# A change to a kernel

A Trainium2 kernel in Tile. Each change is traced through the code before it is run; then its result is given, and at the end why.

## The inputs

From the reference program:

~~~python
D_MODEL = 1024
BATCH = 1
SEQ = 1024
DEPTH = 2
GRID_W = 64
CTX_LEN = 256
N_MIXERS = 2
EPS = 1e-6
RET_HEADS = 4
RET_DK = 256
RET_DV = 512
RET_QK = RET_HEADS * RET_DK
RET_V = RET_HEADS * RET_DV
RET_IN = 2 * RET_QK + 2 * RET_V
RET_CHUNK = 128
ROPE_BASE = 10000.0
LRU_WIDTH = 1280
LRU_BLOCKS = 10
LRU_BW = LRU_WIDTH // LRU_BLOCKS
CONV_W = 4
LRU_C = 8.0
N_RET = (DEPTH + 1) // 2
N_LRU = DEPTH // 2
kernel_name = "hybrid_retention_rglru_prefix_dit"
_drawn_inputs = setup_inputs
def setup_inputs(seed: int = 0) -> dict:
    key = jax.random.key(seed)
    ks = jax.random.split(key, 24)
    f32 = jnp.float32
    nrm = lambda k, shape, s: jax.random.normal(k, shape, f32) * s
    x = nrm(ks[0], (BATCH, SEQ, D_MODEL), 1.0)
    c = nrm(ks[1], (BATCH, D_MODEL), 1.0)
    ctx = nrm(ks[2], (BATCH, CTX_LEN, D_MODEL), 1.0)
    c_ctx = nrm(ks[3], (D_MODEL,), 1.0)
    mod_w = nrm(ks[4], (DEPTH, D_MODEL, 3 * D_MODEL), D_MODEL ** -0.5)
    mod_b = nrm(ks[5], (DEPTH, 3 * D_MODEL), 0.02)
    norm_pre = 1.0 + nrm(ks[6], (DEPTH, D_MODEL), 0.02)
    norm_post = 1.0 + nrm(ks[7], (DEPTH, D_MODEL), 0.02)
    ret_w_in = nrm(ks[8], (N_RET, D_MODEL, RET_IN), D_MODEL ** -0.5)
    base = jnp.log1p(-(2.0 ** (-5.0 - jnp.arange(RET_HEADS, dtype=f32))))
    ret_log_decay = base * (1.0 + nrm(ks[9], (N_RET, 2, RET_HEADS), 0.1))
    ret_gn = 1.0 + nrm(ks[10], (N_RET, RET_V), 0.02)
    ret_w_out = nrm(ks[11], (N_RET, RET_V, D_MODEL), RET_V ** -0.5)
    lru_w_in = nrm(ks[12], (N_LRU, D_MODEL, 2 * LRU_WIDTH), D_MODEL ** -0.5)
    lru_conv_w = nrm(ks[13], (N_LRU, CONV_W, LRU_WIDTH), CONV_W ** -0.5)
    lru_conv_b = nrm(ks[14], (N_LRU, LRU_WIDTH), 0.01)
    lru_w_a = nrm(ks[15], (N_LRU, 2, LRU_BLOCKS, LRU_BW, LRU_BW), LRU_BW ** -0.5)
    lru_b_a = nrm(ks[16], (N_LRU, 2, LRU_WIDTH), 0.01)
    lru_w_x = nrm(ks[17], (N_LRU, 2, LRU_BLOCKS, LRU_BW, LRU_BW), LRU_BW ** -0.5)
    lru_b_x = nrm(ks[18], (N_LRU, 2, LRU_WIDTH), 0.01)
    a_pow_c = jax.random.uniform(ks[19], (N_LRU, 2, LRU_WIDTH), f32, 0.9, 0.999)
    a_base = a_pow_c ** (1.0 / LRU_C)
    lru_lambda = jnp.log(a_base) - jnp.log1p(-a_base)
    lru_w_out = nrm(ks[20], (N_LRU, LRU_WIDTH, D_MODEL), LRU_WIDTH ** -0.5)
    return {"x": x, "c": c, "ctx": ctx, "c_ctx": c_ctx,
            "mod_w": mod_w, "mod_b": mod_b, "norm_pre": norm_pre, "norm_post": norm_post,
            "ret_w_in": ret_w_in, "ret_log_decay": ret_log_decay, "ret_gn": ret_gn, "ret_w_out": ret_w_out,
            "lru_w_in": lru_w_in, "lru_conv_w": lru_conv_w, "lru_conv_b": lru_conv_b,
            "lru_w_a": lru_w_a, "lru_b_a": lru_b_a, "lru_w_x": lru_w_x, "lru_b_x": lru_b_x,
            "lru_lambda": lru_lambda, "lru_w_out": lru_w_out}
def setup_inputs(seed=0):
    import zlib
    import numpy as np
    out = dict(_drawn_inputs(seed))
    spreads = {}
    factors = {'norm_pre': 2.705,
     'norm_post': 4.145,
     'ret_gn': 15.896,
     'lru_conv_b': 5.751,
     'lru_b_a': 64.0,
     'lru_b_x': 46.96}
    for name, (base, spread) in spreads.items():
        noise = np.random.default_rng([zlib.crc32(name.encode()), seed]).standard_normal(out[name].shape)
        drawn = base * np.exp(spread * noise) if base else spread * noise
        out[name] = __import__('jax').numpy.asarray(drawn.astype(out[name].dtype))
    for name, factor in factors.items():
        out[name] = (out[name] * factor).astype(out[name].dtype)
    return out
~~~

## The kernel

This version passes the check below. Parts that the changes do not touch are left out, as marked.

~~~python
from contextlib import ExitStack
import numpy as np
import concourse.bass as bass
import concourse.tile as tile
from concourse import mybir
from concourse._compat import with_exitstack
F = mybir.dt.float32
R = mybir.dt.float32r
BF = mybir.dt.bfloat16
AF = mybir.ActivationFunctionType
ALU = mybir.AluOpType
PSUM = bass.MemoryType.PSUM
DRAM = bass.MemoryType.DRAM
P = 128
D = 1024
KT = D // P
SEQ = 1024
CTX = 256
NTOK = SEQ + CTX
H = 4
DK = 256
DV = 512
# ... lines 23 to 25 left out
GAP = 4
XW = SEQ + GAP + CTX
# ... lines 28 to 48 left out
def hybrid_kernel(ctx: ExitStack, tc: tile.TileContext, x, cx, cst, rope, par, rows, ldec,
                  mod0, modw, wru, wro, wlx, wlg, wgt, wlo, out):
    nc = tc.nc
    V, A, G, T, S = nc.vector, nc.scalar, nc.gpsimd, nc.tensor, nc.sync
# ... lines 53 to 60 left out
    bigp = pool("big")
    def big(shape, dt, name):
        return bigp.tile(shape, dt, tag="big", name=name, bufs=NBIG)
# ... lines 64 to 86 left out
    def rms_rstd(ss):
        V.tensor_scalar(ss, ss, 1.0 / D, EPS, ALU.mult, ALU.add)
        A.activation(ss, ss, AF.Sqrt)
        V.reciprocal(ss, ss)
    GN = (512, 512, 256)
    class Tokens:
# ... lines 93 to 95 left out
        def alloc(self, g, ctx_tile=big):
            for i in range(2):
                if g == 2:
                    self.t[g, i] = ctx_tile([P, KT, C], R, f"{self.name}c{i}")
                else:
                    for a in range(2):
                        self.t[g, a, i] = big([P, 4, 512], R, f"{self.name}{g}{a}{i}")
        def at(self, i, g, k, n=1):
# ... lines 104 to 111 left out
    def w1_load(h, u, raw=None, pair=None):
        if raw is None:
            raw = wp.tile([P, D], F, tag="raw", name="raw", bufs=2)
# ... lines 115 to 121 left out
        raw, wh, wl = (t[:, lo:hi] for t in w)
# ... lines 123 to 137 left out
    cs = epa.tile([P, 2, SEQ], F, name="cs")
# ... lines 139 to 142 left out
    def pbank(name, bufs=6):
# ... lines 144 to 152 left out
    def squares(xts, junk, ss, js):
        for j in js:
            A.activation(junk(), xts[j], AF.Square, accum_out=ss[:, j:j + 1])
    def norm_x(xts, ss):
        rms_rstd(ss[:, 0:len(xts)])
        for j, xt in enumerate(xts):
            if j == 3:
                A.activation(xt, xt, AF.Copy, scale=ss[:, j:j + 1])
            else:
                V.tensor_scalar(xt, xt, ss[:, j:j + 1], None, ALU.mult)
# ... lines 163 to 165 left out
    def modulate(src, dst, g, k, on_y, on_l):
# ... lines 167 to 172 left out
        else:
            V.tensor_scalar(dst, src, gain, shift, ALU.mult, ALU.add)
# ... lines 175 to 191 left out
    def mod_mul(acc, mw):
        for kt in range(KT):
# ... lines 194 to 196 left out
            else:
                V.scalar_tensor_tensor(o, mw[:, kt, :], a, o, ALU.mult, ALU.add)
        V.tensor_tensor(acc[:, 0, :], acc[:, 0, :], acc[:, 1, :], ALU.add)
# ... lines 200 to 203 left out
    V.scalar_tensor_tensor(npg, prm[:, V_SC:V_SC + KT], 1.0, prm[:, V_NP:V_NP + KT], ALU.add, ALU.mult)
# ... lines 205 to 208 left out
    xT = [big([P, 4, 512], F, f"xT{a}") for a in range(2)]
    raws = [big([P, 2, D], F, f"raws{a}") for a in range(2)]
# ... lines 211 to 275 left out
    split_a(4, on=V)
# ... lines 277 to 290 left out
    for k in range(2, KT):
# ... lines 292 to 294 left out
        if k == 5:
            xts = load_x(1, sp_x)
            w6 = w1_load(0, 9, None, big([P, 2, D], R, "un9"))
# ... lines 298 to 320 left out
    start_order.close()
# ... lines 322 to 346 left out
    with ExitStack() as st:
        ep = None
        def mod_vec(layer, kind, vecs):
            accs = [ep.tile([P, D], F, tag=f"acc{w}", name="acc") for w in vecs]
            for k in range(KT):
                mw = ep.tile([P, D], F, tag="mwl", name="mwl", bufs=2)
                S.dma_start(mw, modw[layer, k * P:(k + 1) * P, kind * D:(kind + 1) * D])
                for w, acc in zip(vecs, accs):
                    if k == 0:
                        V.tensor_scalar(acc, mw, act[:, k, w:w + 1], None, ALU.mult)
                    else:
                        V.scalar_tensor_tensor(acc, mw, act[:, k, w:w + 1], acc, ALU.mult, ALU.add)
            return accs
        def mod_sum(layer, kind, vecs, accs):
            for w, acc in zip(vecs, accs):
                if kind == 2:
                    dst = ep.tile([P, D], F, tag="mwl", name="dst", bufs=2)
                    S.dma_start(dst, rows[2 + layer:3 + layer, :].rearrange("o d -> (o d)").partition_broadcast(P))
                    for n in range(2):
                        ps = psa.tile([P, 512], F, tag="md", name="ps_m")
                        T.matmul(ps, ones, acc[:, n * 512:(n + 1) * 512], start=True, stop=True)
                        V.tensor_tensor(dst[:, n * 512:(n + 1) * 512], ps, dst[:, n * 512:(n + 1) * 512], ALU.add)
# ... lines 369 to 371 left out
                else:
                    dst = gm(layer, w, 1 - kind)
                    bias = (V_SC if kind else V_SH) + layer * KT
                    for a in range(2):
# ... lines 376 to 379 left out
                        V.tensor_tensor(dst[:, 4 * a:4 * a + 4], ps.rearrange("p (b c) -> p b c", c=P)[:, :, 0],
                                        prm[:, bias + 4 * a:bias + 4 * a + 4], ALU.add)
                    if kind == 1:
                        V.scalar_tensor_tensor(dst, dst, 1.0, prm[:, V_NP + layer * KT:V_NP + (layer + 1) * KT],
                                               ALU.add, ALU.mult)
        def decays():
# ... lines 386 to 392 left out
            for h in range(H):
# ... lines 394 to 396 left out
                V.scalar_tensor_tensor(m, ct[:, 0], lf, m, ALU.mult, ALU.add)
                A.activation(m, m, AF.Exp)
                G.tensor_tensor(m, m, ct[:, 2], ALU.add)
# ... lines 400 to 404 left out
        def rates():
# ... lines 406 to 410 left out
            V.tensor_scalar(s, e, 2.0, None, ALU.add)
# ... lines 412 to 414 left out
            V.tensor_scalar(r, z, 1.0 / 19, 1.0 / 17, ALU.mult, ALU.add)
            for n in (15, 13, 11, 9, 7, 5, 3, 1):
                V.tensor_tensor(r, r, z, ALU.mult)
                V.tensor_scalar(r, r, 1.0 / n, None, ALU.add)
            V.tensor_tensor(r, r, s, ALU.mult)
            V.tensor_scalar(s, lam, -1.0, 0.0, ALU.mult, ALU.max)
            V.scalar_tensor_tensor(r, r, 2.0, s, ALU.mult, ALU.add)
# ... lines 422 to 433 left out
        def finish_kq(h, g, kq, pse):
# ... lines 435 to 448 left out
            G.tensor_tensor(o2[:, 1], r[1, 0], r[0, 1], ALU.add)
# ... lines 450 to 497 left out
        st0.close()
# ... lines 499 to 534 left out
    epa_st.close()
# ... lines 536 to 538 left out
    ra = pool("retA", p2, side="right")
    def big2(shape, dt, name):
        return b2p.tile(shape, dt, tag="big2", name=name, bufs=2)
    def raw2(name, src):
        raw = ra.tile([P, 2, C], F, tag="raw2", name=name, bufs=3)
        S.dma_start(raw, src)
        return raw
    def raw4(name):
        return ra.tile([P, D], F, tag="raw4", name=name, bufs=2)
    def raw_v(h, c):
        raw = raw4("vraw").rearrange("p (a b) -> p a b", a=2)
        S.dma_start(raw, dv[h][c])
        return raw
    def load_v(h, c, raw=None):
        raw = raw_v(h, c) if raw is None else raw
        vh = ra.tile([P, 2, DV], R, tag="vh", name="vh", bufs=2)
        vl = ra.tile([P, 2, DV], R, tag="vl", name="vl", bufs=2)
# ... lines 556 to 564 left out
    def load_q(h, c, raw=None):
        return split_qk(ra, raw2("qraw", dq[h][c]) if raw is None else raw, "q", 2)
    def load_kd(h, d, c, raw=None):
        if raw is None:
            raw = raw2("ktraw", dkt[h][c])
        kd = (ra if d else rc).tile([P, 2, 2, DK], R, tag="kd", name="kd")
        kh, kl = kd[:, 0], kd[:, 1]
# ... lines 572 to 577 left out
    def state_half(bank, h, d, st_, e, kk, vv):
# ... lines 579 to 586 left out
        else:
            V.scalar_tensor_tensor(st_["t"][:, e, :], st_["t"][:, e, :], cd[:, h, d:d + 1], ps, ALU.mult, ALU.add)
# ... lines 589 to 619 left out
    def back_step(bank, h, i):
        c = BC[i]
        if c:
            qq = bq.pop((h, i))
            for qt in range(2):
                ps = q_state(bank, qq, spB[h], qt)
                o = ra.tile([P, DV], F, tag="opart", name="opart", bufs=8)
# ... lines 627 to 634 left out
    def gate_pieces():
        for u in range(4):
            w = w1_unit(3, 8 + u)
            for g in range(3):
                g_piece(ra, 3, u, g, w, "raw2", 3)
                yield
    rc = None
    class Step:
        pass
    def fwd_load(h, c, raws=(None, None)):
        s = Step()
        s.h, s.c = h, c
        raw = raw2("kraw", dk[h][c]) if raws[0] is None else raws[0]
        if (h, c) == (0, 0):
            kk = ra.tile([P, 2, 2, C], R, tag="kd", name="kT")
        else:
            kk = rc.tile([P, 2, 2, C], R, name="kT")
        A.activation(kk[:, 0], raw, AF.Copy)
        split_l(G, kk[:, 1], raw, kk[:, 0])
        s.kT = kk[:, 0], kk[:, 1]
        s.q = load_q(h, c, raws[1])
        if raws[0] is None:
            s.v = load_v(h, c)
        return s
    back_load(0, 0)
    pieces = gate_pieces()
    for i, n in enumerate((3, 3, 3, 3)):
        if i == 3:
            cur = fwd_load(0, 0)
        for _ in range(n):
            next(pieces)
        back_step(pbank, 0, i)
        back_load(0, i + 1)
    psa_st.close()
    p1.close()
    p2l = ExitStack()
    rd = pool("retD", p2, side="right")
    rc = pool("retC", p2l)
    p2s = ExitStack()
    pa_st = ExitStack()
    psa2 = pool("ps_a", pa_st, PSUM)
    psm = pool("ps_m", p2s, PSUM)
    psy = pool("ps_y", p2s, PSUM)
    def bank_m(name):
        return psm.tile([P, 512], F, tag="m", name=name, bufs=4)
    def bank_a(name):
        return psa2.tile([P, 512], F, tag="a", name=name, bufs=2)
    def bank_y(name):
        return psy.tile([P, 512], F, tag="y", name=name, bufs=2)
    yac, wo = {}, {}
    h2 = Tokens("h2")
    def raw_wo(h, k, raw=None):
        raw = raw4("woraw") if raw is None else raw
        S.dma_start(raw, wro[(4 * h + k) * P:(4 * h + k + 1) * P, :])
        return raw
    def load_wo(h, k, raw=None):
        raw = raw_wo(h, k) if raw is None else raw
        w = big([P, 2, D], R, "wo")
        gn = prm[:, V_GN + 4 * h + k:V_GN + 4 * h + k + 1]
        A.activation(w[:, 0, :], raw, AF.Copy, scale=gn)
        V.scalar_tensor_tensor(w[:, 1, :], raw, gn, w[:, 0, :].bitcast(F), ALU.mult, ALU.subtract)
        wo[h, k] = w
    def out_proj(s, qt, later=False):
        oh, ol = s.og[qt]
        t = 2 * s.c + qt
        pys = [bank_y("py") for _ in range(2)]
        for k in range(4):
            w = wo[s.h, k]
            for i, (o_, w_) in enumerate(((oh, 0), (oh, 1), (ol, 0))):
                for n in range(2):
                    T.matmul(pys[n], o_[:, k, :], w[:, w_, n * 512:(n + 1) * 512],
                             start=k == 0 and i == 0, stop=k == 3 and i == 2)
        def add():
            for n in range(2):
                dst = yac[s.c][:, qt, n * 512:(n + 1) * 512]
                if s.h == 0:
                    A.activation(dst, pys[n], AF.Copy)
                else:
                    V.tensor_tensor(dst, pys[n], dst, ALU.add)
        if later:
            return add
        add()
    gn = [None]
    class Finish:
        def __init__(self, t):
            self.t = t
            self.y = yac[t // 2][:, t % 2, :]
            self.ss = rd.tile([P, 2], F, tag="ssl", name="ssl", bufs=3)
        def load(self):
            t = self.t
            self.xt = raw4("xt")
            S.dma_start(self.xt, cx[t * P:(t + 1) * P, :] if t < 2 else x[(t - 2) * P:(t - 1) * P, :])
        def load_gate(self):
            t = self.t
            if t in (0, 2):
                gn[0] = rd.tile([P, D], F, tag="gn", name="gn")
                S.dma_start(gn[0], dgn[0 if t else 1].rearrange("o d -> (o d)").partition_broadcast(P))
        def square(self, i):
            junk = rd.tile([P, D], BF, tag="t2", name="junk", bufs=4)
            A.activation(junk, self.y, AF.Square, accum_out=self.ss[:, i:i + 1])
        def root(self, i):
            ss = self.ss[:, i:i + 1]
            V.tensor_scalar(ss, ss, 1.0 / D, EPS, ALU.mult, ALU.add)
            A.activation(ss, ss, AF.Sqrt)
        def gate(self):
            ss = self.ss[:, 0:1]
            V.reciprocal(ss, ss)
            V.scalar_tensor_tensor(self.y, self.y, ss, gn[0], ALU.mult, ALU.mult)
            G.tensor_tensor(self.y, self.y, self.xt, ALU.add)
        def store(self):
            if self.t >= 2:
                G.dma_start(dx1[self.t - 2], self.y)
        def norm(self, xn):
            ss = self.ss[:, 1:2]
            V.reciprocal(ss, ss)
            for lo, o in zip(range(0, D, D // len(xn)), xn):
                A.activation(o, self.y[:, lo:lo + D // len(xn)], AF.Copy, scale=ss)
    def convert(c, xn, ks=range(0, KT, 2), lo_on=(V, G)):
        which = int(c == 0)
        g, lo = (2, 0) if c == 0 else divmod((c - 1) * C, 512)
        if lo == 0 and ks[0] == 0:
            h2.alloc(g, big2)
        for k in ks:
            ps = bank_a("xnT").rearrange("p (a b) -> p a b", a=2)
            y = rd.tile([P, 512], F, tag="t2", name="y", bufs=4).rearrange("p (a b) -> p a b", a=2)
            for a in range(2):
                for j in range(2):
                    m, o = divmod(k + a, KT // len(xn[j]))
                    T.transpose(ps[:, a, j * P:(j + 1) * P], xn[j][m][:, o * P:(o + 1) * P], ident)
            for a in range(2):
                gain, shift = (gm(1, which, i)[:, k + a:k + a + 1] for i in range(2))
                if a:
                    A.activation(y[:, a, :], ps[:, a, :], AF.Identity, bias=shift, scale=gain)
                else:
                    V.tensor_scalar(y[:, a, :], ps[:, a, :], gain, shift, ALU.mult, ALU.add)
            h_ = h2.at(0, g, k, 2)[:, :, lo:lo + C]
            l_ = h2.at(1, g, k, 2)[:, :, lo:lo + C]
            A.activation(h_, y, AF.Copy)
            split_l(lo_on[k // 2 % 2], l_, y, h_)
    def in_v(j):
        return ra.tile([P, D], F, tag=("vh", "vl")[j], name="xnl", bufs=2)
    seq = [(h, c) for h in range(H) for c in range(5)]
    for k in range(4):
        load_wo(0, k)
    prev = None
    mask = None
    def load_mask(h):
        m = rc.tile([P, 2 * C], F, tag="mask", name="mask")
        S.dma_start(m, dmask[h].rearrange("p a b -> p (a b)"))
        return m
    def scores(s, between=None):
        ps = bank_a("sc")
        for kt in range(2):
            n = 0
            for e in range(2):
                for a, b in ((0, 0), (0, 1), (1, 0)):
                    T.matmul(ps[:, kt * C:(kt + 1) * C], s.kT[a][:, e, kt * P:(kt + 1) * P], s.q[b][:, e, :],
                             start=n == 0, stop=n == 5)
                    n += 1
        sf = rd.tile([P, 2 * C], F, tag="t2", name="sf", bufs=4)
        sh = rc.tile([P, 2 * C], R, tag="sch", name="sch")
        sl = rc.tile([P, 2 * C], R, tag="scl", name="scl")
        V.tensor_tensor(sf, ps, mask, ALU.mult)
        A.activation(sh, sf, AF.Copy)
        if between:
            between()
        split_l(V, sl, sf, sh)
        s.sc = (sh, sl)
    def from_state(s):
        for qt in range(2):
            pf = q_state(bank_m, s.q, spF[s.h], qt)
            op = opart[s.h, s.c, qt]
            V.scalar_tensor_tensor(op, pf, qdec(s.h, 0, qt), op, ALU.mult, ALU.add)
# ... lines 808 to 810 left out
    def within(s, qt):
# ... lines 812 to 817 left out
                n += 1
        if s.c:
            op = opart.pop((s.h, s.c, qt))
            V.tensor_tensor(op, o, op, ALU.add)
        else:
            op = rd.tile([P, DV], F, tag="t2", name="o0", bufs=4)
            V.tensor_copy(op, o)
        s.os.append(op)
    def stats(s, qt):
        if qt == 0:
            s.mv = rd.tile([P, 2, 2], F, tag="mv", name="mv", bufs=3)
        bs = rd.tile([P, 6], F, tag="bs", name="bs", bufs=3)
        V.bn_stats(bs, s.os[qt])
        V.bn_aggr(s.mv[:, qt], bs)
    def root(s):
        s.rs = rd.tile([P, 2, 2], F, tag="rs", name="rs", bufs=3)
        V.tensor_scalar(s.rs[:, :, 0], s.mv[:, :, 1], EPS, None, ALU.add)
        A.activation(s.rs[:, :, 0], s.rs[:, :, 0], AF.Sqrt)
    def group_norm(s):
        rs = s.rs
        V.reciprocal(rs[:, :, 0], rs[:, :, 0])
        V.scalar_tensor_tensor(rs[:, :, 1], s.mv[:, :, 0], -1.0, rs[:, :, 0], ALU.mult, ALU.mult)
        for qt in range(2):
            A.activation(s.os[qt], s.os[qt], AF.Identity, bias=rs[:, qt, 1:2], scale=rs[:, qt, 0:1])
    def gated(s):
        s.og, ogs = [], []
        for qt in range(2):
            pt_ = bank_a("ogT").rearrange("p (a b) -> p a b", a=4)
            for k in range(4):
                T.transpose(pt_[:, k, :], s.os[qt][:, k * P:(k + 1) * P], ident)
            og = rd.tile([P, 4, P], F, tag="t2", name="og", bufs=4)
            V.tensor_tensor(og, pt_, s.sg[:, :, qt * P:(qt + 1) * P], ALU.mult)
            oh = rd.tile([P, 4, P], R, tag="oh", name="oh", bufs=2)
            A.activation(oh, og, AF.Copy)
            ogs.append((oh, og))
        for oh, og in ogs:
            ol = rd.tile([P, 4, P], R, tag="ol", name="ol", bufs=2)
            split_l(V, ol, og, oh)
            s.og.append((oh, ol))
    for si, (h, c) in enumerate(seq[:-5]):
        s = cur
        s.os = []
        if c == 0:
            mask = load_mask(h)
        if h == 0:
            yac[c] = big([P, 2, D], F, "yac")
        if c == 0:
            back_load(h + 1, 0)
        scores(s)
        if si == 0:
            back_step(bank_m, 0, 4)
        if c:
            from_state(s)
        if prev is not None:
            out_proj(prev, 0)
        if c < 4:
            kd = load_kd(h, 0, c)
            sF = state_of(stF, h)
        load_sg(s)
        for qt in range(2):
            within(s, qt)
            if c < 4:
                state_half(bank_m, h, 0, sF, qt, kd, s.v)
        for qt in range(2):
            stats(s, qt)
        root(s)
        group_norm(s)
        if c < 4:
            spF[h] = state_split(sF["t"], 0)
        if prev is not None:
            out_proj(prev, 1)
        if c == 0 and h:
            for k in range(4):
                load_wo(h, k)
        back_step(bank_m, h + 1, c)
        if c < 4:
            back_load(h + 1, c + 1)
        cur = fwd_load(*seq[si + 1])
        gated(s)
        prev = s
# ... lines 898 to 903 stand in the diff
    def xn_pair():
        return [[ra.tile([P, D], F, tag="kd", name="xnl")],
                [ra.tile([P, DV], F, tag="opart", name="xnl", bufs=8) for _ in range(2)]]
    def xn_v():
        return [[in_v(j)] for j in range(2)]
    def fin(c, j):
        return fins.get((c, j))
    late = None
    for c in range(5):
        s = cur
# ... lines 914 to 919 stand in the diff
        def piece():
            if pieces:
                pieces.pop(0)()
# ... lines 923 to 945 stand in the diff
        if c < 3:
            ktraw = raw2("ktraw", dkt[h][c + 1])
        if oa:
            oa.square(1)
            oa.root(1)
        if fb:
            fb.gate()
# ... lines 953 to 959 stand in the diff
        if fb:
            fb.square(1)
        add()
        if fb:
            fb.root(1)
        if fa:
            fa.square(0)
        if c < 4:
# ... lines 968 to 974 stand in the diff
        if fa:
            fa.root(0)
        if c < 4:
            state_half(bank_m, h, 0, sF, 0, kd, s.v)
            sp = state_both(0)
            A.activation(sp[0][:, 0], sF["t"][:, 0], AF.Copy)
        piece()
        within(s, 1)
        stats(s, 1)
        root(s)
        if c < 4:
# ... lines 986 to 992 stand in the diff
            fa.store()
        if c < 4:
            split_l(V, sp[1][:, 1], sF["t"][:, 1], sp[0][:, 1])
            spF[h] = sp
# ... lines 997 to 1013 stand in the diff
    wraws = None
    def unit(src, tag, w=D, bufs=3, dst=None, on=G, raw=None):
        dst = dst or wp2
        if raw is None:
            raw = wraws.tile([P, w], F, tag="raw", name="raw", bufs=2)
        S.dma_start(raw, src)
        wh = dst.tile([P, w], R, tag=tag + "h", name="wh", bufs=bufs)
        wl = dst.tile([P, w], R, tag=tag + "l", name="wl", bufs=bufs)
        A.activation(wh, raw, AF.Copy)
        split_l(on, wl, raw, wh)
        return wh, wl
    wxs = {}
    xrps = [big([P, XW + 3], F, f"xrp{i}") for i in range(2)]
    for t_ in xrps:
        V.memset(t_[:, 0:2], 0.0)
        V.memset(t_[:, 2 + SEQ:2 + SEQ + GAP], 0.0)
        V.memset(t_[:, XW + 2:XW + 3], 0.0)
    GO = (0, 512, SEQ)
    XO = (2, 2 + 512, 2 + SEQ + GAP)
    def proj(w, g, ps=None):
        ps = bank_a("pj") if ps is None else ps
        for k in range(KT):
            for i, (w_, x_) in enumerate(((0, 0), (0, 1), (1, 0))):
                T.matmul(ps[:, :GN[g]], w[w_][:, k * P:(k + 1) * P], h2.at(x_, g, k)[:, 0, :],
                         start=k == 0 and i == 0, stop=k == KT - 1 and i == 2)
        return ps
    def project_x(b, g, ps=None):
        if b not in wxs:
            wxs[b] = unit(wlx[b], "wx")
# ... lines 1043 to 1087 stand in the diff
    lp = pool("lru", lst, side="right")
    def wt(nm):
        return lp.tile([P, NTOK], F, tag="wt", name=nm, bufs=10)
    def stage_x(b, done=(), both=None):
        xrp = xrps[b % 2]
        for g in (2, 0, 1):
            if g not in done:
                project_x(b, g)
        xc = wt("xc")
        def cw(j):
            return prm[:, V_CW + 4 * b + j:V_CW + 4 * b + j + 1]
        for o, i, n in ((SEQ, SEQ + GAP, CTX), (0, 0, SEQ)):
            V.tensor_scalar(xc[:, o:o + n], xrp[:, i + 2:i + 2 + n], cw(2), prm[:, V_CB + b:V_CB + b + 1],
                            ALU.mult, ALU.add)
            for j in (0, 1, 3):
                V.scalar_tensor_tensor(xc[:, o:o + n], xrp[:, i + j:i + j + n], cw(j), xc[:, o:o + n],
                                       ALU.mult, ALU.add)
        xh, xl = both or [lp.tile([P, NTOK], R, tag=f"xc{i}", name=f"xc{i}") for i in "hl"]
        def split():
            A.activation(xh, xc, AF.Copy)
            split_l(V, xl, xc, xh)
        if both:
            return xc, (xh, xl), split
        split()
        return xc, (xh, xl)
    def stage_g(b):
        w = unit(wlg[b], "wx") if b else wlg0
        gs = lp.tile([P, SEQ], F, tag="gs", name="gs", bufs=3)
        for g in range(2):
            ps = proj(w, g) if b or g else psg0[:, 0:512]
            o = gs[:, g * 512:(g + 1) * 512]
            A.activation(o, ps, AF.Sigmoid)
            V.tensor_tensor(o, ps, o, ALU.mult)
        return gs
    def gate(b, q, wg, xx, alloc=wt):
        pg = bank_g()
        for g in range(3):
            for i, (w_, x_) in enumerate(((0, 0), (0, 1), (1, 0))):
                T.matmul(pg[:, GO[g]:GO[g] + GN[g]], wg[w_][:, q * P:(q + 1) * P],
                         xx[x_][:, GO[g]:GO[g] + GN[g]], start=i == 0, stop=i == 2)
        d, isx = divmod(q, 2)
        bcol = (V_BX if isx else V_BA) + d * NB + b
        s = alloc(f"gate{q}")
        A.activation(s, pg[:, 0:NTOK], AF.Sigmoid, bias=prm[:, bcol:bcol + 1])
        return s
    def decay(b, gates, allocs=(wt, wt), between=None):
        ats = []
        for d in range(2):
            r = gates[2 * d]
            at = allocs[d]("a")
            col = d * NB + b
            A.activation(at, r, AF.Exp, scale=spc[:, 1, col:col + 1])
            A.activation(r, r, AF.Tanh, scale=spc[:, 0, col:col + 1])
            ats.append(at)
            if d == 0 and between:
                between()
        return ats
    def weigh(d, ats, gates):
        r, qd = gates[2 * d], wt("qd")
        G.tensor_tensor(qd, ats[d], ats[d], ALU.mult)
        V.scalar_tensor_tensor(r, qd, 1.0, r, ALU.add, ALU.mult)
    def stage_r1(b, xc, xx):
        wg = wgs.pop(b)
        gates = [gate(b, q, wg, xx) for q in range(4)]
        ats = decay(b, gates)
        for d in range(2):
            weigh(d, ats, gates)
            G.tensor_tensor(gates[2 * d + 1], gates[2 * d + 1], xc, ALU.mult)
        return ats, gates
    def stage_r2(b, ats, gates, gs, on=G):
        for d in range(2):
            A.activation(gates[2 * d], gates[2 * d], AF.Sqrt)
        hs = []
        for d in range(2):
            at, qd, hh = ats[d], gates[2 * d], gates[2 * d + 1]
            V.tensor_tensor(qd, qd, hh, ALU.mult)
            def dr(a, lo, hi):
                return a[:, lo:hi][:, ::-1] if d else a[:, lo:hi]
            V.tensor_tensor_scan(dr(hh, SEQ, NTOK), dr(at, SEQ, NTOK), dr(qd, SEQ, NTOK), 0.0, ALU.mult, ALU.add)
            last = hh[:, SEQ:SEQ + 1] if d else hh[:, NTOK - 1:NTOK]
            V.tensor_tensor_scan(dr(hh, 0, SEQ), dr(at, 0, SEQ), dr(qd, 0, SEQ), last, ALU.mult, ALU.add)
            hs.append(hh)
        hsum = hs[0][:, 0:SEQ]
        V.tensor_tensor(hsum, hsum, hs[1][:, 0:SEQ], ALU.add)
# ... lines 1172 to 1175 left out
    def load_wg(b, on=G):
        wgs[b] = unit(wgt[b], "wg", 4 * P, 1, lp, on)
# ... lines 1178 to 1189 left out
        return op_.tile([P, D], F, tag="raw", name="raw", bufs=2)
    def load_wl(k, hi=A, lo=V, raw=None):
        w = big([P, 2, D], R, "wl")
        raw = raw_op() if raw is None else raw
# ... lines 1194 to 1212 left out
    def split_g(b, gs):
        both = [op_.tile([P, SEQ], R, tag="og89", name="og89", bufs=4) for _ in range(2)]
# ... lines 1215 to 1218 left out
    def mm4(py, t, k, ns=range(2)):
# ... lines 1220 to 1224 left out
    def finish(t, py, step=D):
        xr = fp.tile([P, D], F, tag="xr", name="xr", bufs=2)
        S.dma_start(xr, dx1[t])
        ss = fp.tile([P, 2], F, tag="ss", name="ss", bufs=2)
        z = fp.tile([P, D], F, tag="z", name="z", bufs=2)
        for n in range(2):
            junk = fp.tile([P, 512], BF, tag="junk", name="junk", bufs=2)
            A.activation(junk, py[n], AF.Square, accum_out=ss[:, n:n + 1])
            V.tensor_tensor(z[:, n * 512:(n + 1) * 512], py[n], gn1[:, n * 512:(n + 1) * 512], ALU.mult)
        V.tensor_tensor(ss[:, 0:1], ss[:, 0:1], ss[:, 1:2], ALU.add)
        rms_rstd(ss[:, 0:1])
        for lo in range(0, D, step):
            hi = lo + step
            V.scalar_tensor_tensor(z[:, lo:hi], z[:, lo:hi], ss[:, 0:1], xr[:, lo:hi], ALU.mult, ALU.add)
            S.dma_start(out[0, t * P:(t + 1) * P, lo:hi], z[:, lo:hi])
    def bank_p():
        py = py4.tile([P, 2, 512], F, tag="py", name="py", bufs=3)
        return [py[:, n, :] for n in range(2)]
    xw9 = [big([P, NTOK + 4 * P], R, "xw9") for _ in range(2)]
# ... lines 1244 to 1251 left out
    raws = [big([P, 2, D], F, "raws") for _ in range(2)]
    wst_b = [load_wl(0, A, V, raws[0][:, 0])]
    raw9 = wraws.tile([P, 4 * P], F, tag="raw", name="raw", bufs=2)
# ... lines 1255 to 1257 left out
    gates8 = [gate(NB - 2, 0, wg, xx)]
    split9()
    gates8.append(gate(NB - 2, 1, wg, xx))
# ... lines 1261 to 1263 left out
    gates8.append(gate(NB - 2, 2, wg, xx))
    wst_b[0]()
    gates8.append(gate(NB - 2, 3, wg, xx))
    G.tensor_tensor(gates8[3], gates8[3], xc8, ALU.mult)
    wst.close()
    op_ = pool("o4", p3)
    def wt_big(nm):
        return big([P, NTOK], F, nm)
# ... lines 1272 to 1277 left out
    gates9 = [gate(NB - 1, 0, wg, xx9)]
    gates9.append(gate(NB - 1, 1, wg, xx9))
# ... lines 1280 to 1283 left out
    gates9.append(gate(NB - 1, 2, wg, xx9, wt_op))
    wst_b[3]()
    gates9.append(gate(NB - 1, 3, wg, xx9, wt_op))
# ... lines 1287 to 1289 left out
    px_st.close()
# ... lines 1291 to 1315 left out
    lst.close()
# ... lines 1317 to 1319 left out
    tail.close()
    fp = pool("fin", p3, side="right")
# ... lines 1322 to 1327 left out
        py = bank_p() if t in (5, 6) else [bank_a("py") for _ in range(2)]
# ... lines 1329 to 1333 left out
    py_st.close()
    pa_st.close()
    p3.close()
def _tables():
# ... lines 1338 to 1356 left out
    row = np.repeat(np.arange(SEQ // grid_w, dtype=np.float32), grid_w)
    col = np.tile(np.arange(grid_w, dtype=np.float32), SEQ // grid_w)
# ... lines 1359 to 1363 left out
def kernel(**inputs):
# ... lines 1365 to 1390 left out
    wa, wx = a["lru_w_a"][0], a["lru_w_x"][0]
    wgt = np.stack([wa[0], wx[0], wa[1], wx[1]], axis=2).reshape(NB, P, 4 * P)
    arrays = {
        "x": a["x"][0], "ctx": a["ctx"][0], "cst": cst, "rope": rope, "par": par, "rows": rows,
        "ldec": a["ret_log_decay"][0].reshape(-1), "mod0": mod0, "modw": a["mod_w"], "wru": wru, "wro": a["ret_w_out"][0],
        "wlx": wl[0], "wlg": wl[1], "wgt": wgt, "wlo": a["lru_w_out"][0],
# ... lines 1397 to 1403 left out
    args.append(nc.dram_tensor("out_0", (1, SEQ, D), F, kind="ExternalOutput").ap())
# ... lines 1405 to 1408 left out
~~~

## The check

Each version is built for the chip and then run in the instruction-level simulator with its race detector on. The run must end, and the outputs must be finite and agree with the reference within bounds. A version can fail by a data race, a semaphore race, a deadlock, NaN or inf, wrong values, a read of memory that it has not written, or a refusal by the build. The simulator fills memory that was never written with NaN and refuses most reads of bytes that still belong to an earlier tile. Tile gives a tile its slot at its first write; tiles of one tag take their slots in the order in which the code first writes them, while other ready work may be reordered; a deadlock over slots is found when the kernel is built.

## Change 1, to the kernel above

~~~diff
--- before.py
+++ after.py
@@ -898,6 +898,7 @@
     last_order = ExitStack()
     last_order.enter_context(tc.manual_schedule())
     h = H - 1
+    wraw = {0: raw_wo(h, 0, ra.tile([P, D], F, tag="kd", name="woraw"))}
     mask = load_mask(h)
     fins = {}
     xnl = {}
@@ -914,6 +915,7 @@
         s.os = []
         fa = None
         oa, fb = fin(c - 2, 0), fin(c - 2, 1)
+        na, nb = fin(c - 3, 0), fin(c - 3, 1)
         if c:
             fa = fins[c - 1, 0] = Finish(2 * c - 2)
         pieces = [lambda k=k: convert(c - 3, xnl[c - 3], (k,), (G, G)) for k in range(0, KT, 2)] if c > 2 else []
@@ -923,23 +925,25 @@
         scores(s, late)
         load_sg(s)
         if c == 1:
-            for k in (1, 2):
+            for k in (1, 2, 3):
                 load_wo(h, k, wraw[k])
         if fa:
             fa.load()
         if c == 0:
             ktraw = raw2("ktraw", dkt[h][0])
-            wraw = {0: raw_wo(h, 0), 3: raw_wo(h, 3, ra.tile([P, D], F, tag="kd", name="woraw"))}
+            wraw[1] = raw_wo(h, 1)
         if c < 4:
             raws = [raw2("raw", d[h][c + 1]) for d in (dk, dq)]
         if fb:
             fb.square(0)
+        if na:
+            xnl[c - 3] = xn_pair()
+            na.norm(xnl[c - 3][0])
+            nb.norm(xnl[c - 3][1])
         if c:
             from_state(s)
         if fb:
             fb.root(0)
-        if c == 1:
-            load_wo(h, 3, wraw[3])
         if c < 4:
             kd = load_kd(h, 0, c, ktraw)
             sF = state_of(stF, h)
@@ -953,7 +957,6 @@
             fb.store()
         if fa:
             fa.load_gate()
-        piece()
         add = out_proj(prev, 0, True)
         if c < 4:
             vraw = raw_v(h, c + 1)
@@ -968,7 +971,7 @@
             cur = fwd_load(h, c + 1, raws)
         if c == 0:
             load_wo(h, 0, wraw[0])
-            wraw[1] = raw_wo(h, 1)
+            wraw[3] = raw_wo(h, 3, ra.tile([P, D], F, tag="kd", name="woraw"))
         piece()
         within(s, 0)
         stats(s, 0)
@@ -986,7 +989,6 @@
             split_l(V, sp[1][:, 0], sF["t"][:, 0], sp[0][:, 0])
             state_half(bank_m, h, 0, sF, 1, kd, s.v)
             A.activation(sp[0][:, 1], sF["t"][:, 1], AF.Copy)
-        piece()
         group_norm(s)
         if fa:
             fa.gate()
@@ -997,17 +999,13 @@
             cur.v = load_v(h, c + 1, vraw)
         if c == 0:
             wraw[2] = raw_wo(h, 2)
-        if oa:
-            xnl[c - 2] = (xn_pair, xn_pair, xn_v)[c - 2]()
-            oa.norm(xnl[c - 2][0])
-            fb.norm(xnl[c - 2][1])
         late = out_proj(prev, 1, True)
         if fa:
             fb = fins[c - 1, 1] = Finish(2 * c - 1)
             fb.load()
+        piece()
         gated(s)
         prev = s
-    last_order.close()
     p2l.close()
     wst = ExitStack()
     wp2 = pool("w3", wst)
@@ -1043,45 +1041,63 @@
         ps = proj(wxs[b], g, ps)
         A.activation(xrps[b % 2][:, XO[g]:XO[g] + GN[g]], ps[:, :GN[g]], AF.Copy)
     fins[4, 0], fins[4, 1] = Finish(8), Finish(9)
+    (c0, c1), (d0, d1), (e0, e1) = ((fins[c, 0], fins[c, 1]) for c in (2, 3, 4))
+    late()
+    d1.square(0)
+    d1.root(0)
+    xnl[2] = xn_v()
+    c0.norm(xnl[2][0])
+    c1.norm(xnl[2][1])
+    d0.square(1)
+    d0.root(1)
     wxs[0] = unit(wlx[0], "wx", on=V, raw=ra.tile([P, D], F, tag="kd", name="wraw"))
+    add = out_proj(prev, 0, True)
+    d1.gate()
+    d1.store()
+    convert(2, xnl[2], (0, 2))
     wxs[1] = unit(wlx[1], "wx", raw=raw4("wraw"))
+    e0.load()
+    add()
+    e0.square(0)
+    e0.root(0)
+    add = out_proj(prev, 1, True)
+    convert(2, xnl[2], (4, 6))
+    d1.square(1)
+    d1.root(1)
     xnl[3] = xn_v()
-    late()
-    fins[3, 1].square(0)
-    fins[3, 1].root(0)
-    fins[3, 0].square(1)
-    fins[3, 0].root(1)
-    fins[3, 0].norm(xnl[3][0])
-    fins[3, 1].gate()
-    fins[3, 1].store()
-    out_proj(prev, 0)
-    fins[3, 1].square(1)
-    fins[3, 1].root(1)
-    fins[3, 1].norm(xnl[3][1])
-    convert(2, xnl[2])
-    out_proj(prev, 1)
+    d0.norm(xnl[3][0])
+    d1.norm(xnl[3][1])
+    e1.load()
+    e0.gate()
+    e0.store()
+    add()
+    e1.square(0)
+    e1.root(0)
     p2s.close()
     px_st = ExitStack()
     px = pool("ps_g", px_st, PSUM)
-    xnl[4] = xn_v()
-    for j in range(2):
-        f = fins[4, j]
-        f.load()
-        f.square(0)
-        f.root(0)
-        f.gate()
-        f.store()
-        f.square(1)
-        f.root(1)
-        f.norm(xnl[4][j])
-    wlg0 = unit(wlg[0], "wx", raw=raw4("graw"))
     def bank_g():
         return px.tile([P, 1536], F, tag="gt", name="gt", bufs=2)
-    for b in range(2):
-        for g in (2, 0):
-            project_x(b, g, bank_g())
-        convert(3 + b, xnl[3 + b])
+    project_x(0, 2, bank_g())
+    e1.gate()
+    e1.store()
+    e0.square(1)
+    e0.root(1)
+    xnl[4] = xn_v()
+    e0.norm(xnl[4][0])
+    wlg0 = unit(wlg[0], "wx", raw=raw4("graw"))
+    convert(3, xnl[3], (0, 2))
+    project_x(0, 0, bank_g())
+    e1.square(1)
+    e1.root(1)
+    e1.norm(xnl[4][1])
+    convert(3, xnl[3], (4, 6))
+    project_x(1, 2, bank_g())
+    convert(4, xnl[4], (0, 2))
+    project_x(1, 0, bank_g())
+    convert(4, xnl[4], (4, 6))
     psg0 = proj(wlg0, 0, bank_g())
+    last_order.close()
     p2.close()
     wraws = pool("w3raw", wst)
     lst = ExitStack()
~~~

### Trace

1. The diff, hunk by hunk.
 - Setup: `wraw[0]` becomes a DMA into an `ra` tile of tag "kd" (4 KiB per partition).
 - Loop top: `na, nb = fin(c - 3, 0), fin(c - 3, 1)`.
 - After `scores`: `load_wo` for k = 1, 2, 3 at c = 1; `wraw[1]` is a "raw4" tile; `xn_pair` and both norms now come after `fb.square(0)` and serve group c - 3.
 - After `fa.load_gate()`: one `piece()` goes.
 - c = 0: `wraw[3]` moves here, in "kd".
 - Before `group_norm`: one `piece()` goes.
 - Loop end: the `oa`/`fb` norms go; one `piece()` arrives before `gated`; `last_order.close()` goes.
 - Tail: finishes, norms, converts and `project_x` calls are interleaved by hand; `last_order.close()` comes after `psg0`.
 Among the tags concerned: kd, raw4, opart, vh/vl, ssl, t2, big2; PSUM tags a, m, y, gt.

2. Tag "kd" in `ra`. The first write of `wraw[0]` is its DMA before the loop. It is read by `load_wo(h, 0, wraw[0])` at c = 0, and `wraw[3]` is written on the next line. That one is read at c = 1 by `load_wo(h, k, wraw[k])`. The next writer is `na.norm(xnl[0][0])` at c = 3, read by `convert(0, ...)` in the same trip. Trip 4 repeats this for group 1. The tail's `wxs[0]` raw follows. Even with one slot, each earlier reader precedes the next writer. The woraw and xnl tiles of this tag are all 4 KiB, as is `kd`.

3. Tag "raw4", `bufs=2`. In trip 0, `wraw[1]` takes slot A and `vraw` takes B; `load_v(h, c + 1, vraw)` reads B, then `wraw[2]` takes B. In trip 1, `load_wo` empties A and B before `fa.load()`. Then xt0 and `vraw` are live; `fa.gate()` and `load_v` end both before `fb.load()` takes xt1. In trip 2, xt1 and xt2 are live until `fb.gate()` ends xt1 ahead of `vraw`. In the tail, `d1.gate()` ends xt7 before `wxs[1]` and `e0.load()`; e0 and e1 fill two slots, and their gates precede the `graw` tile. No cycle here.

4. Tag "opart", `bufs=8`. At trip 3's `xn_pair`, live tiles belong to c = 3 and c = 4 (four), since c = 2's were last read in the previous `gated`. Two more make six. Trip 4 has fewer. This closes on the pops in `within` and the transposes in `gated`.

5. Tag "ssl": `rd.tile([P, 2], F, tag="ssl", name="ssl", bufs=3)`, unchanged. A tile's first write is `square(0)`, through `accum_out=self.ss[:, i:i + 1]`; its last read is the `scale=ss` activation in `norm`. Finish n denotes token tile n.
 The old order: in trip 1, Finish 0 is squared. In trip 2, Finish 1 (`fb.square(0)`), then Finish 2 (`fa.square(0)`), then the norms of 0 and 1 at the end. The peak is three, which equals `bufs`.

6. The new order by hand.
 - c = 1: `fa` = Finish 0; `fa.square(0)` takes slot 1.
 - c = 2: `fb` = Finish 1 takes slot 2; `fa` = Finish 2 takes slot 3. `na` is `fin(-1, 0)`, which is None, so no norm runs.
 - c = 3: `oa, fb` = Finish 2, Finish 3; `na, nb` = Finish 0, Finish 1. The code writes `fb.square(0)` and only then `na.norm(xnl[c - 3][0])` and `nb.norm(...)`.
 At `fb.square(0)` of Finish 3, slots 1 to 3 hold Finish 0, 1 and 2. Finish 0 and 1 still have the reciprocal and the scaled copy ahead of them in `norm`; Finish 2 still has `oa.square(1)`. A fourth slot is needed where three exist.

7. Can the scheduler move `na.norm` ahead of `fb.square(0)`? Neither depends on the other's data, so free reordering could free slot 1 first. The loop, however, stands inside `last_order.enter_context(tc.manual_schedule())`, opened before it and now closed only after `psg0`. A hand-given schedule keeps the written order, as its name says; its implementation is not printed. Both instructions also use ScalarE: `square` is `A.activation(..., AF.Square, ...)` and `norm` ends in `A.activation(o, ..., AF.Copy, scale=ss)`. The Trainium skill's PSUM page states that the ScalarE queue is strict FIFO. So the square waits for a slot released by an activation queued behind it on the same engine. This is a cycle.

8. It recurs. In trip 4, Finish 2, 3 and 4 are live when Finish 5 is squared, again ahead of `na.norm` for Finish 2. In the tail, `d1.square(0)` (Finish 7) stands before `c0.norm(...)` (Finish 4) with 4, 5 and 6 live. Every handover now wants four slots. Later, `e0.square(0)` comes after both c norms, with only 6 and 7 live, and `e1.square(0)` follows both d norms; those two fit.

9. The pieces. `for k in range(0, KT, 2)` gives four pieces, k = 0, 2, 4, 6. The remaining calls per trip are one before `within(s, 0)`, one before `within(s, 1)` and one before `gated(s)`: three. The old trip had four. In trip 3 the pops are 0, 2, 4; the k = 6 piece stays in the list, which trip 4 rebuilds. In trip 4 group 1 likewise loses k = 6. The tail calls `convert` only for groups 2, 3 and 4. Nothing else printed writes k = 6 and 7 of h2 for the context or the first 256 tokens.

10. Is that read? `project_x(0, 2, bank_g())` goes through `proj`, whose `for k in range(KT)` takes `h2.at(x_, g, k)` up to k = 7, from the `big2` tiles allocated by `h2.alloc`. These bytes have no writer under that tile. This would be a read of unwritten or earlier-tile bytes, but only when the program runs.

11. The remaining places. `bank_y` has two slots: each `out_proj(..., True)` fills both, and `late()` and `add()` empty them before the next call in the tail. `p2s.close()` follows the last `add()`. `bank_g` has two slots; `project_x` evacuates each before two further calls. `xn_v` uses vh and vl with two slots each; xnl[2], xnl[3] and xnl[4] meet a completed convert of the tile two earlier before reuse: `convert(2, ..., (4, 6))` precedes `xnl[3]`'s norms, and xnl[4] takes the second slots. `wraw` keys 1, 2 and 3 are all set in trip 0 before the c = 1 reads.

12. Weighing. Two faults stand. The unconverted k = 6, 7 blocks are certain on any schedule, but they are met only in a run. The ssl cycle is met at the build, since a slot deadlock is found there, and it follows from the written order under `manual_schedule`. Forecast: the build stops on a deadlock over the three ssl slots at c = 3; if the scheduler did free the order, the unwritten h2 read would come next.

Verdict before the run: it deadlocks (chance of passing: 2 in 100).

### Result

The version deadlocked.

~~~text
DeadlockException: Deadlock detected!
Tile ssl_9695 (needed by I-9751, InstActivation from kernel.py::734) is waiting for a slot of tag 'ssl' (without tag= or offset=, a tile's tag is its name) of pool 'retD' (bufs=3); all of that tag's slots are held by ssl_9285, ssl_9474, ssl_9499.
Tile vraw_9817 (needed by I-9818, InstDMACopy from kernel.py::550) is waiting for a slot of tag 'raw4' of pool 'retA' (bufs=2); all of that tag's slots are held by xt_9696, xt_9744.
If the tiles on a line above must be live at the same time, raise bufs= for their tag or give some of them another tag.
  line 1421, in kernel: with tile.TileContext(nc) as tc:
~~~

## Trying a fix

Step 6: `ssl_9695` is Finish 3, blocked at `square`; the three held slots are Finish 0, 1, 2. `vraw_9817` only waits behind that, for xt3's `gate`. `ssl` needs four. Step 9's fourth `piece()` returns too; the `xrps` memsets move, as `big` would need 13 slots there.

~~~diff
--- before.py
+++ after.py
@@ -720,5 +720,5 @@
             self.t = t
             self.y = yac[t // 2][:, t % 2, :]
-            self.ss = rd.tile([P, 2], F, tag="ssl", name="ssl", bufs=3)
+            self.ss = rd.tile([P, 2], F, tag="ssl", name="ssl", bufs=4)
         def load(self):
             t = self.t
@@ -990,4 +990,5 @@
             state_half(bank_m, h, 0, sF, 1, kd, s.v)
             A.activation(sp[0][:, 1], sF["t"][:, 1], AF.Copy)
+        piece()
         group_norm(s)
         if fa:
@@ -1023,8 +1024,4 @@
     wxs = {}
     xrps = [big([P, XW + 3], F, f"xrp{i}") for i in range(2)]
-    for t_ in xrps:
-        V.memset(t_[:, 0:2], 0.0)
-        V.memset(t_[:, 2 + SEQ:2 + SEQ + GAP], 0.0)
-        V.memset(t_[:, XW + 2:XW + 3], 0.0)
     GO = (0, 512, SEQ)
     XO = (2, 2 + 512, 2 + SEQ + GAP)
@@ -1079,4 +1076,8 @@
     def bank_g():
         return px.tile([P, 1536], F, tag="gt", name="gt", bufs=2)
+    for t_ in xrps:
+        V.memset(t_[:, 0:2], 0.0)
+        V.memset(t_[:, 2 + SEQ:2 + SEQ + GAP], 0.0)
+        V.memset(t_[:, XW + 2:XW + 3], 0.0)
     project_x(0, 2, bank_g())
     e1.gate()
~~~

Four `ssl` slots cover every handover, and four pieces write k = 0 to 7 of both groups. At the old memsets three `yac`, four `wo`, four `h2` and two `xrps` tiles need 13 slots; the LRU pools leave room for at most 12. After the last `add()` the peak is 11. Risks: the extra slot's few bytes in `retD`, and tail waits that the first deadlock hid, since `NBIG` and several pools are left out. Chance of passing: 77 in 100.

The patched version passed the check.

The run confirms that four `ssl` slots, four pieces and the moved memsets together pass; the patched version was not run on a chip. It cures the fault at the price of one more `ssl` slot, and it takes back the removal of one `piece()`. The returned `piece()` and the memset move were not tested alone. "After the last `add()` the peak is 11" is false: by the written order trip 4 reaches 11, and after `add()` at most 10 are live until `last_order.close()`. That the LRU pools leave room for at most 12 rests on left-out lines, `NBIG` among them, and no message shows it.

## Why change 1 failed

From the message: tiles of one tag live at once must not exceed its `bufs`. A write that waits for a slot whose releasing read is written later on the same engine deadlocks when the order is held, as the result shows it was under `tc.manual_schedule()`.

Before the change, the norms of Finish 0 and 1 closed trip 2, ahead of the next `fb.square(0)`, so three slots were enough.

On a chip. The build stops while the instructions are being ordered, so no program exists and nothing reaches a chip.

The trace in hindsight. The forecast was right. Step 6 decided it, with three holders and a square written ahead of the norms that free them.

Step 7 rests on a guess, "keeps the written order, as its name says"; the strict FIFO only orders what has been queued. The result settles that the norms were not moved ahead.

Step 11 is false where "xnl[2], xnl[3] and xnl[4] meet a completed convert of the tile two earlier": only xnl[4] does, after `convert(2, ...)`. xnl[2] and xnl[3] follow the vh/vl tiles of `load_v`, last read in the loop.

The second fault of steps 9 and 10 was never run alone; the patched version has the fourth `piece()`, so it lacks it. No step looks at the `xrps` memsets, which the later `last_order.close()` brings under the manual schedule, so "Two faults stand" in step 12 was not a complete check. The patched version moves them; no run shows whether the move was needed.

To carry over. When a change moves a tile's last reader behind the first write of a later tile of the same tag under a manual schedule, count the tiles live at that write against `bufs`. When calls that pop a list of pieces are moved, count the pops per trip against the pieces.
